# A change to a kernel

A Trainium2 kernel in Tile for eight cores. Each change is traced through the code before it is run; then its result is given, and at the end why.

## The inputs

From the reference program:

~~~python
D_MODEL = 1024
BATCH = 1
SEQ = 1024
DEPTH = 1
HEAD_DIM = 64
NSA_HEADS = 8
NSA_KV = 2
NSA_REP = NSA_HEADS // NSA_KV
RWKV_HEADS = 8
NSA_WIDTH = NSA_HEADS * HEAD_DIM
RWKV_WIDTH = RWKV_HEADS * HEAD_DIM
MIX_WIDTH = NSA_WIDTH + RWKV_WIDTH
KV_WIDTH = NSA_KV * HEAD_DIM
ROPE_DIM = HEAD_DIM // 4
ROPE_THETA = 500000.0
CMP_BLOCK = 32
CMP_STRIDE = 16
CMP_HIDDEN = 256
SEL_BLOCK = 64
SEL_TOPK = 8
WINDOW = 512
Q_BLOCK = 128
DECAY_RANK = 64
ICLR_RANK = 64
RWKV_SHIFT_WIDTH = 3 * RWKV_WIDTH + DECAY_RANK + ICLR_RANK
IN_SIZES = (NSA_WIDTH, KV_WIDTH, KV_WIDTH, KV_WIDTH, KV_WIDTH, KV_WIDTH, KV_WIDTH,
            3 * NSA_HEADS, NSA_WIDTH, RWKV_SHIFT_WIDTH, RWKV_WIDTH)
IN_WIDTH = sum(IN_SIZES)
SCALE = HEAD_DIM ** -0.5
RMS_EPS = 1e-6
GN_EPS = 64e-5
NEG_INF = -1e30
FORCE_BONUS = 1e3
kernel_name = "hymba_nsa_rwkv7_hybrid"
_drawn_inputs = setup_float32
def setup_float32(seed: int = 0) -> dict:
    key = jax.random.key(0)
    ks = jax.random.split(key, 24)
    f32 = jnp.float32
    def nrm(k, shape, scale):
        return jax.random.normal(k, shape, f32) * scale
    L = DEPTH
    return {
        "x": nrm(ks[0], (BATCH, SEQ, D_MODEL), 1.0),
        "norm_g": 1.0 + nrm(ks[1], (L, D_MODEL), 0.05),
        "w_in": nrm(ks[2], (L, D_MODEL, IN_WIDTH), D_MODEL ** -0.5),
        "cmp_pos_k": nrm(ks[3], (L, CMP_BLOCK, HEAD_DIM), 0.1),
        "cmp_w1_k": nrm(ks[4], (L, CMP_BLOCK * HEAD_DIM, CMP_HIDDEN), (CMP_BLOCK * HEAD_DIM) ** -0.5),
        "cmp_w2_k": nrm(ks[5], (L, CMP_HIDDEN, HEAD_DIM), CMP_HIDDEN ** -0.5),
        "cmp_pos_v": nrm(ks[6], (L, CMP_BLOCK, HEAD_DIM), 0.1),
        "cmp_w1_v": nrm(ks[7], (L, CMP_BLOCK * HEAD_DIM, CMP_HIDDEN), (CMP_BLOCK * HEAD_DIM) ** -0.5),
        "cmp_w2_v": nrm(ks[8], (L, CMP_HIDDEN, HEAD_DIM), CMP_HIDDEN ** -0.5),
        "shift_mu": jax.random.uniform(ks[9], (L, RWKV_SHIFT_WIDTH), f32),
        "decay_w0": jax.random.uniform(ks[10], (L, RWKV_WIDTH), f32, -4.0, 1.0),
        "decay_up": nrm(ks[11], (L, DECAY_RANK, RWKV_WIDTH), 0.1 * DECAY_RANK ** -0.5),
        "iclr_a0": nrm(ks[12], (L, RWKV_WIDTH), 0.5),
        "iclr_up": nrm(ks[13], (L, ICLR_RANK, RWKV_WIDTH), 0.5 * ICLR_RANK ** -0.5),
        "k_k": 0.85 + nrm(ks[14], (L, RWKV_WIDTH), 0.05),
        "k_a": 1.0 + nrm(ks[15], (L, RWKV_WIDTH), 0.05),
        "r_k": nrm(ks[16], (L, RWKV_WIDTH), 0.1),
        "gn_w": 1.0 + nrm(ks[17], (L, RWKV_WIDTH), 0.05),
        "gn_b": nrm(ks[18], (L, RWKV_WIDTH), 0.02),
        "w_out": nrm(ks[19], (L, MIX_WIDTH, D_MODEL), MIX_WIDTH ** -0.5),
        "final_g": 1.0 + nrm(ks[20], (D_MODEL,), 0.05),
    }
def setup_float32(seed=0):
    import zlib
    import numpy as np
    out = dict(_drawn_inputs(seed))
    spreads = {}
    factors = {'cmp_pos_k': 8.0,
     'cmp_w1_k': 3.713,
     'cmp_w2_k': 3.753,
     'cmp_pos_v': 6.011,
     'decay_up': 8.0,
     'k_k': 6.378,
     'k_a': 2.952,
     'gn_w': 3.099,
     'gn_b': 7.681}
    for name, (base, spread) in spreads.items():
        noise = np.random.default_rng([zlib.crc32(name.encode()), seed]).standard_normal(out[name].shape)
        drawn = base * np.exp(spread * noise) if base else spread * noise
        out[name] = __import__('jax').numpy.asarray(drawn.astype(out[name].dtype))
    for name, factor in factors.items():
        out[name] = (out[name] * factor).astype(out[name].dtype)
    return out
def setup_inputs():
    return {k: jnp.asarray(v).astype(jnp.bfloat16) for k, v in setup_float32(0).items()}
~~~

## The kernel

This version passes the check below.

~~~python
import numpy as np
import ml_dtypes
import concourse.bass as bass
from concourse import mybir
BF = mybir.dt.bfloat16
F32 = mybir.dt.float32
AF = mybir.ActivationFunctionType
ALU = mybir.AluOpType
AX = mybir.AxisListType
EIGHT = ("core_a", "core_b", "hbm")
GROUPS = [list(range(8))]
NEG = -1e30
RMS_EPS = 1e-6
GN_EPS = 64e-5
def input_shard_spec():
    s = {"x": (None, EIGHT, None), "decay_up": (None, None, EIGHT), "iclr_up": (None, None, EIGHT)}
    for n in ("decay_w0", "iclr_a0", "k_k", "k_a", "r_k", "gn_w", "gn_b"):
        s[n] = (None, EIGHT)
    return s
def _bf(a):
    return np.ascontiguousarray(a).astype(ml_dtypes.bfloat16)
def _rope_rows(pos):
    inv = 500000.0 ** (-np.arange(8, dtype=np.float64) / 8)
    ang = inv[:, None] * pos[None, :].astype(np.float64)
    return np.concatenate([np.cos(ang)] * 2, 0), np.concatenate([np.sin(ang)] * 2, 0)
def _common():
    c = np.zeros((128, 720), np.float32)
    r = np.arange(128)
    d = r % 64
    c[:, 0:128] = np.eye(128)
    t = np.arange(64)
    c[:, 128:192] = d[:, None] < t[None, :]
    c[:, 192:256] = d[:, None] <= t[None, :]
    c[:, 256:320] = d[:, None] == t[None, :]
    bd = (r[:, None] // 64 == r[None, :] // 64).astype(np.float32)
    c[:, 320:448] = bd
    c[:, 448:576] = np.eye(128) - bd / 64
    p = np.zeros((64, 64), np.float32)
    for m in range(8):
        p[m + 8, m] = -1
        p[m, m + 8] = 1
    c[0:64, 576:640] = p
    c[64:128, 640:704] = p
    ci = np.arange(64)[:, None] * 16
    s0 = np.arange(16)[None, :] * 64
    ov = np.clip(np.minimum(ci + 32, s0 + 64) - np.maximum(ci, s0), 0, None) / 32.0
    ov[63] = 0
    c[0:64, 704:720] = ov
    return _bf(c)
PC_W = 512 + 512 + 8 + 4 * 128 + 64
def _percore():
    out = np.zeros((8, 128, PC_W), np.float32)
    for pid in range(8):
        t = pid // 2
        o = out[pid]
        j = np.arange(8)
        i = np.arange(32)
        tok = (128 * j[:, None] + 32 * t + i[None, :]).reshape(-1)
        cs, sn = _rope_rows(tok)
        o[0:64, 0:256] = 1
        o[0:16, 0:256] = cs
        o[0:16, 256:512] = sn
        row = np.arange(128)
        ri = row % 32
        tk = 128 * j[None, :] + 32 * t + ri[:, None]
        c = np.arange(64)
        ok = (16 * c[None, None, :] + 31 <= tk[:, :, None]) & (c[None, None, :] < 63)
        o[:, 512:1024] = np.where(ok, 0, NEG).reshape(128, 512)
        o[:, 1024:1032] = tk >= 31
        k = np.arange(128)
        mN = np.where(k[None, :] <= 32 * t + ri[:, None], 0, NEG)
        fN = np.where(k[None, :] > 32 * t + ri[:, None], 0, NEG)
        o[:, 1032:1160] = mN
        o[:, 1160:1288] = mN.T
        o[:, 1288:1416] = fN
        o[:, 1416:1544] = fN.T
        jq = row // 32
        b = np.arange(16)
        for jj in range(2):
            tok2 = 128 * (4 * jj + jq) + 32 * t + ri
            tb = (tok2 // 64)[:, None]
            val = b[None, :] <= tb
            forced = (b[None, :] == 0) | (b[None, :] == tb) | (b[None, :] == tb - 1)
            o[:, 1544 + 16 * jj:1560 + 16 * jj] = val
            o[:, 1576 + 16 * jj:1592 + 16 * jj] = np.where(val, 1000.0 * forced, -1.0)
    return _bf(out)
def _ktab():
    out = np.zeros((8, 128, 512), np.float32)
    for pid in range(8):
        tok = 128 * pid + np.arange(128)
        cs, sn = _rope_rows(tok)
        o = out[pid]
        o[:, 0:128] = 1
        for g in range(2):
            o[64 * g:64 * g + 16, 0:128] = cs
            o[64 * g:64 * g + 16, 128:256] = sn
        for b in range(16):
            o[64 + b, 256:384] = tok // 64 == b
        o[96, 256:512] = 1
    return _bf(out)
def kernel(tc, ins, outs):
    nc = tc.nc
    V, S, G, T, SY = nc.vector, nc.scalar, nc.gpsimd, nc.tensor, nc.sync
    pid = nc.partition_id()
    grp = pid % 2
    w_in = ins["w_in"][0].rearrange("(t p) c -> p t c", p=128)
    from contextlib import ExitStack
    es = ExitStack()
    pool = es.enter_context(tc.sbuf_pool(name="sb", bufs=1))
    pr = es.enter_context(tc.psum_pool(name="pr", bufs=3))
    pn = es.enter_context(tc.psum_pool(name="pn", bufs=2))
    pf_ = es.enter_context(tc.psum_pool(name="pf", bufs=2))
    p1 = es.enter_context(tc.psum_pool(name="p1", bufs=1))
    hs = [slice(0, 64), slice(64, 128)]
    def sb(name, shape, dt=BF, **k):
        return pool.tile(shape, dt, name=name, **k)
    def R(name, dt=F32, cols=512):
        return pr.tile([128, cols], dt, name=name, tag="r")
    def N(name, dt=F32, cols=512):
        return pn.tile([128, cols], dt, name=name, tag="n")
    N_ = N
    def F_(name, dt=F32, cols=512):
        return pf_.tile([128, cols], dt, name=name, tag="f")
    def exchange(out, inp, **k):
        with tc.collective(replica_groups=GROUPS, shared_outs=[out], sems=1) as cc:
            (r,) = cc.sems
            inc = cc.remote_dma_broadcast_einops(out, inp, remote_sem=r, **k)
            cc.wait_inc(r, inc, acquire=[out])
    S.preload_act_table_set("natural_log_exp_and_others")
    xs = sb("xs", [128, 1024])
    SY.dma_start(out=xs[:], in_=ins["x"][0])
    cm = sb("cm", [128, 720])
    SY.dma_start(out=cm[:], in_=nc.inline_tensor(_common(), name="c_common")[:, :])
    ng = sb("ng", [128, 8])
    SY.dma_start(out=ng[:], in_=ins["norm_g"][0].rearrange("(k p) -> p k", p=128))
    wlow = sb("wlow", [128, 8, 128])
    SY.dma_start(out=wlow[:], in_=w_in[:, :, 3352:3480])
    wrkv = sb("wrkv", [128, 8, 3, 64])
    for k in (1, 0, 2):
        SY.dma_start(out=wrkv[:, :, k, :], in_=w_in[:, :, bass.ds(pid * 64 + 1816 + 512 * k, 64)])
    wkc = sb("wkc", [128, 8, 256])
    SY.dma_start(out=wkc[:], in_=w_in[:, :, 512:768])
    posn = sb("posn", [64, 2, 64])
    for k, n in enumerate("kv"):
        SY.dma_start(out=posn[32 * k:32 * k + 32], in_=ins["cmp_pos_" + n][0].unsqueeze(1).to_broadcast([32, 2, 64]))
    PR = sb("PR", [12, 128])
    def prow(r, n, ap):
        SY.dma_start(out=PR[r:r + n, :].rearrange("o (b d) -> o b d", b=2), in_=ap.unsqueeze(1).to_broadcast([n, 2, 64]))
    prow(0, 3, ins["shift_mu"][0:1, 0:1536].rearrange("o (a b) -> (o a) b", b=512)[:, bass.ds(pid * 64, 64)])
    prow(3, 2, ins["shift_mu"][0:1, 1536:1664].rearrange("o (a b) -> (o a) b", b=64))
    for k, n in enumerate(("decay_w0", "iclr_a0", "k_k", "k_a", "r_k", "gn_w", "gn_b")):
        prow(5 + k, 1, ins[n][0:1, :])
    UP = sb("UP", [128, 2, 64])
    for hf in range(2):
        SY.dma_start(out=UP[hs[hf], 0, :], in_=ins["decay_up"][0])
        SY.dma_start(out=UP[hs[hf], 1, :], in_=ins["iclr_up"][0])
    ident = cm[:, 0:128]
    masksc = cm[:, 128:256]
    I2 = cm[:, 256:320]
    onesbd = cm[:, 320:448]
    cmat = cm[:, 448:576]
    perm = cm[:, 576:704]
    ov = cm[0:64, 704:720]
    ngf = sb("ngf", [128, 8], F32)
    V.tensor_copy(ngf[:], ng[:])
    ss = sb("ss", [128, 1], F32)
    rst = sb("rst", [128, 1], F32)
    xn = sb("xn", [128, 1024], tag="xn")
    eps1 = sb("eps1", [128, 2], F32)
    V.memset(eps1[:, 0:1], RMS_EPS)
    V.memset(eps1[:, 1:2], GN_EPS)
    S.activation(xn[:], xs[:], AF.Square, scale=1.0 / 32, accum_out=ss[:])
    S.activation(rst[:], ss[:], AF.Ln, bias=eps1[:, 0:1])
    S.activation(rst[:], rst[:], AF.Exp, scale=-0.5)
    V.tensor_scalar(xn[:], xs[:], rst[:], None, ALU.mult)
    xmine = sb("xmine", [128, 8, 128])
    for u in range(2):
        xtp = R("xtp", BF, 1024) if u == 0 else N("xtp1", BF, 1024)
        for k in range(4):
            T.transpose(xtp[:, 128 * k:128 * k + 128], xn[:, 512 * u + 128 * k:512 * u + 128 * k + 128], ident)
        if u == 0:
            last_evac = V.tensor_tensor(xmine[:, 0:4], xtp[:, 0:512].rearrange("p (k t) -> p k t", k=4), ng[:, 0:4].unsqueeze(2).to_broadcast([128, 4, 128]), ALU.mult)
        else:
            for k in range(4):
                S.activation(xmine[:, 4 + k], xtp[:, 128 * k:128 * k + 128], AF.Copy, scale=ngf[:, 4 + k:5 + k])
    xT = sb("xT", [128, 8, 8, 128], tag="xT")
    exchange(xT[:], xmine[:], repeat="R p k t -> S p R k t")
    def late(out, in_):
        i = SY.dma_start(out=out, in_=in_)
        tc.add_manual_dep(i.ins, last_evac.ins.name, mybir.DependencyInfo(mybir.DependencyClass.Sync, mybir.DependencyReason.DATA), reason="late")
    KVst = sb("KVst", [128, 4, 2, 386])
    KCst = sb("KCst", [128, 4, 2, 256], tag="KCst")
    KCall = sb("KCall", [128, 65, 32])
    KVall = sb("KVall", [128, 8, 386])
    xq = sb("xq", [128, 8, 8, 32])
    qx = [sb("qa", [128, 8, 4, 32]), sb("qw", [128, 8, 4, 32])]
    G.memset(KVst[:, 0, :, 256:386].rearrange("p g (b d) -> p g b d", b=2)[:, :, :, 64:65], 1.0)
    G.memset(KCall[:, 64, :], 0.0)
    for b in range(2):
        G.memset(qx[b][64:128], 0.0)
    wq = sb("wq", [128, 8, 256])
    late(wq[:], w_in[:, :, bass.ds(grp * 256, 256)])
    w1 = sb("w1", [128, 2, 16, 256], tag="w1")
    w2 = sb("w2", [128, 2, 2, 64])
    for k, n in enumerate("kv"):
        late(w1[:, k], ins["cmp_w1_" + n][0].rearrange("(k p) h -> p k h", p=128))
        late(w2[:, k], ins["cmp_w2_" + n][0].rearrange("(k p) h -> p k h", p=128))
    wkv = sb("wkv", [128, 8, 512], tag="wkv")
    late(wkv[:], w_in[:, :, 768:1280])
    ktd = nc.inline_tensor(_ktab(), name="c_ktab")
    kt_ = sb("kt_", [128, 256])
    late(kt_[:], ktd[bass.ds(pid, 1), :, 0:256].rearrange("o p x -> (o p) x"))
    for g in range(2):
        late(KVst[64:128, 0, g, 0:256], ktd[bass.ds(pid, 1), 64:128, 256:512].rearrange("o p x -> (o p) x"))
    pc = sb("pc", [128, PC_W])
    late(pc[:], nc.inline_tensor(_percore(), name="c_percore")[bass.ds(pid, 1)].rearrange("o p x -> (o p) x"))
    wgl = sb("wgl", [128, 8, 12])
    late(wgl[:], w_in[:, :, bass.ds(grp * 12 + 1280, 12)])
    wgn = sb("wgn", [128, 8, 256])
    late(wgn[:], w_in[:, :, bass.ds(grp * 256 + 1304, 256)])
    wg = sb("wg", [128, 8, 64])
    late(wg[:], w_in[:, :, bass.ds(pid * 64 + 3480, 64)])
    wo = sb("wo", [128, 8, 1024])
    late(wo[:], ins["w_out"][0].rearrange("(k p) n -> p k n", p=128))
    fg = sb("fg", [128, 1024])
    late(fg[:], ins["final_g"][:].partition_broadcast(128))
    prp = R("prp")
    T.matmul(prp[:, 0:12], lhsT=PR[:], rhs=ident[0:12, 0:12], start=True, stop=True)
    P = sb("P", [128, 12], F32)
    V.tensor_copy(P[:], prp[:, 0:12])
    Q = sb("Q", [128, 16], F32)
    V.tensor_scalar(Q[:, 0:5], P[:, 0:5], -1.0, 1.0, ALU.mult, ALU.add)
    V.tensor_scalar(Q[:, 5:7], P[:, 5:7], 0.5, None, ALU.mult)
    V.tensor_scalar(Q[:, 7:8], P[:, 7:8], -1.0, None, ALU.mult)
    V.tensor_scalar(Q[:, 8:9], P[:, 8:9], 0.5, None, ALU.mult)
    V.tensor_scalar(Q[:, 9:10], P[:, 8:9], -0.5, 1.0, ALU.mult, ALU.add)
    rkm = sb("rkm", [128, 128])
    V.tensor_scalar(rkm[:], onesbd, P[:, 9:10], None, ALU.mult)
    def xr(hf, kt):
        return xT[:, 4 * hf:4 * hf + 4, kt, :]
    def proj(wap, name):
        ps = R(name)
        for kt in range(8):
            for hf in range(2):
                T.matmul(ps[hs[hf], :], lhsT=wap(kt), rhs=xr(hf, kt), start=kt == 0, stop=kt == 7)
        return ps
    def shifted(ps, mi, name):
        raw = pool.tile([128, 513], BF, name=name + "_r", tag="raw", bufs=2)
        cur = pool.tile([128, 512], BF, name=name + "_c", tag="cur", bufs=2)
        G.memset(raw[0:64, 0:1], 0.0)
        S.activation(raw[:, 1:513], ps[:], AF.Copy, scale=P[:, mi:mi + 1])
        V.tensor_copy(raw[64:128, 0:1], raw[0:64, 512:513])
        S.activation(cur[:], ps[:], AF.Copy, scale=Q[:, mi:mi + 1])
        t = sb(name, [128, 512])
        V.tensor_tensor(t[:], raw[:, 0:512], cur[:], ALU.add)
        return t
    v3 = lambda ap: ap.rearrange("p (c t) -> p c t", t=64)
    c8 = lambda ap: ap.rearrange("p (c t) -> p c t", c=8)
    st = {}
    def r_proj1():
        wd = shifted(proj(lambda kt: wlow[:, kt, 0:64], "pwd"), 3, "wd")
        ad = shifted(proj(lambda kt: wlow[:, kt, 64:128], "pad"), 4, "ad")
        tw = sb("tw", [128, 512], tag="tw")
        S.activation(tw[:], wd[:], AF.Tanh)
        wpre = R("wpre")
        for hf in range(2):
            T.matmul(wpre[hs[hf], :], lhsT=UP[hs[hf], 0, :], rhs=tw[hs[hf], :], start=True, stop=True)
        th = sb("th", [128, 512], F32, tag="th")
        S.activation(th[:], wpre[:], AF.Tanh, bias=Q[:, 5:6], scale=0.5)
        pk = proj(lambda kt: wrkv[:, kt, 1, :], "pk")
        lw = sb("lw", [128, 512], F32, tag="lw")
        c1 = -0.5 * float(np.exp(-0.5))
        S.activation(lw[:], th[:], AF.Copy, bias=c1, scale=c1)
        rmask = sb("rmask", [128, 512])
        G.memset(rmask[:], 1.0)
        G.memset(v3(rmask[:])[:, :, 0:1], 0.0)
        L = sb("L", [128, 512], F32, tag="L")
        V.tensor_tensor_scan(L[:], rmask[:], lw[:], 0.0, ALU.mult, ALU.add)
        apre = R("apre")
        for hf in range(2):
            T.matmul(apre[hs[hf], :], lhsT=UP[hs[hf], 1, :], rhs=ad[hs[hf], :], start=True, stop=True)
        k0 = shifted(pk, 1, "k0")
        ta = sb("ta", [128, 512])
        S.activation(ta[:], apre[:], AF.Tanh, bias=Q[:, 6:7], scale=0.5)
        L3 = v3(L[:])
        E = sb("E", [128, 8, 65])
        G.memset(E[:, :, 0:1], 1.0)
        S.activation(E[:, :, 1:65], L3, AF.Exp)
        Pn = sb("Pn", [128, 8, 64])
        S.activation(Pn[:], L3, AF.Exp, scale=-1.0)
        PCd = sb("PCd", [128, 8], F32)
        S.activation(PCd[:, 1:8].unsqueeze(2), L3[:, 0:7, 63:64], AF.Exp)
        S.activation(PCd[64:128, 0:1].unsqueeze(2), L3[0:64, 7:8, 63:64], AF.Exp)
        kkn = sb("kkn", [128, 512])
        V.tensor_scalar(kkn[:], k0[:], Q[:, 7:8], None, ALU.mult)
        sq = sb("sq", [128, 512], tag="sq")
        S.activation(sq[:], kkn[:], AF.Square)
        ssp = R("ssp")
        for c in range(8):
            for hf in range(2):
                T.matmul(ssp[hs[hf], c:c + 1], lhsT=sq[hs[hf], 64 * c:64 * c + 64], rhs=onesbd[hs[hf], 64 * hf:64 * hf + 1], start=True, stop=True)
        am = sb("am", [128, 512])
        S.activation(am[:], ta[:], AF.Identity, bias=Q[:, 9:10], scale=Q[:, 8:9])
        kp = sb("kp", [128, 512])
        V.tensor_tensor(kp[:], k0[:], am[:], ALU.mult)
        na = sb("na", [128, 512])
        V.tensor_scalar(na[:], ta[:], -0.5, -0.5, ALU.mult, ALU.add)
        V.tensor_tensor(na[:], na[:], kkn[:], ALU.mult)
        SC = sb("SC", [128, 8], F32)
        V.tensor_scalar(SC[:], ssp[:, 0:8], 1e-24, None, ALU.max)
        V.reciprocal(SC[:], SC[:])
        b0 = na
        AR = sb("AR", [128, 8, 2, 64], tag="AR")
        V.tensor_tensor(AR[:, :, 0, :], v3(kkn[:]), E[:, :, 0:64], ALU.mult)
        BK = sb("BK", [128, 8, 2, 64], tag="BK")
        for hf in range(2):
            V.tensor_tensor(BK[hs[hf], :, hf, :], v3(b0[:])[hs[hf]], Pn[hs[hf]], ALU.mult)
            V.tensor_tensor(BK[hs[hf], :, 1 - hf, :], v3(kp[:])[hs[hf]], Pn[hs[hf]], ALU.mult)
        st.update(E=E, AR=AR, BK=BK, kp=kp, PCd=PCd, SC=SC)
    def r_proj2():
        E, AR, kp = st["E"], st["AR"], st["kp"]
        r0 = shifted(proj(lambda kt: wrkv[:, kt, 0, :], "pr"), 0, "r0")
        V.tensor_tensor(AR[:, :, 1, :], v3(r0[:]), E[:, :, 1:65], ALU.mult)
        v0 = shifted(proj(lambda kt: wrkv[:, kt, 2, :], "pv"), 2, "v0")
        rk = sb("rk", [128, 512])
        G.tensor_tensor(rk[:], r0[:], kp[:], ALU.mult)
        st.update(v0=v0, rk=rk)
    def r_scores():
        AR, BK, v0 = st["AR"], st["BK"], st["v0"]
        SCT = sb("SCT", [128, 16, 128])
        for u in range(2):
            for q in range(2):
                ps = R("sct")
                for cc in range(4):
                    T.matmul(ps[:, 128 * cc:128 * cc + 128], lhsT=BK[hs[q], 4 * u + cc].rearrange("p a t -> p (a t)"), rhs=AR[hs[q], 4 * u + cc].rearrange("p a t -> p (a t)"), start=True, stop=True)
                c = 8 * q + 4 * u
                V.tensor_tensor(SCT[:, c:c + 4, :], ps[:].rearrange("p (c t) -> p c t", c=4), masksc.unsqueeze(1).to_broadcast([128, 4, 128]), ALU.mult)
        natBK = sb("natBK", [128, 16, 64])
        for q in range(2):
            ps = R("nbk")
            for cc in range(8):
                T.matmul(ps[:, 64 * cc:64 * cc + 64], lhsT=BK[hs[q], cc].rearrange("p a t -> p (a t)"), rhs=I2[hs[q]], start=True, stop=True)
            S.activation(natBK[:, 8 * q:8 * q + 8, :], c8(ps[:]), AF.Copy)
        ZV = sb("ZV", [128, 16, 64])
        ps = R("vn")
        for cc in range(8):
            for q in range(2):
                T.matmul(ps[hs[1 - q], 64 * cc:64 * cc + 64], lhsT=v0[hs[q], 64 * cc:64 * cc + 64], rhs=I2[hs[q]], start=True, stop=True)
        for q in range(2):
            S.activation(ZV[hs[1 - q], 8 * q:8 * q + 8, :], c8(ps[hs[1 - q], :]), AF.Copy)
        st.update(SCT=SCT, natBK=natBK, ZV=ZV)
    def r_inv():
        SCT = st["SCT"]
        NFs = {}
        N0 = sb("N0", [128, 8, 64], tag="Np0")
        for q in range(2):
            V.tensor_tensor(N0[hs[q]], SCT[hs[q], 8 * q:8 * q + 8, 0:64], st["SC"][hs[q]].unsqueeze(2).to_broadcast([64, 8, 64]), ALU.mult)
        ps = R("an")
        for cc in range(8):
            for q in range(2):
                T.matmul(ps[hs[q], 64 * cc:64 * cc + 64], lhsT=N0[hs[q], cc, :], rhs=I2[hs[q]], start=True, stop=True)
        An = sb("A0", [128, 8, 64], tag="A0")
        S.activation(An[:], c8(ps[:]), AF.Copy)
        F = sb("F0", [128, 8, 64], tag="F0")
        V.tensor_tensor(F[:], N0[:], I2.unsqueeze(1).to_broadcast([128, 8, 64]), ALU.add)
        Np = N0
        for lev in range(1, 7):
            if lev < 6:
                pq_ = R("pq_")
                for cc in range(8):
                    for q in range(2):
                        T.matmul(pq_[hs[q], 64 * cc:64 * cc + 64], lhsT=An[hs[q], cc, :], rhs=Np[hs[q], cc, :], start=True, stop=True)
                pa2 = R("pa2")
                for cc in range(8):
                    for q in range(2):
                        T.matmul(pa2[hs[q], 64 * cc:64 * cc + 64], lhsT=Np[hs[q], cc, :], rhs=An[hs[q], cc, :], start=True, stop=True)
                Np2 = sb("N%d" % lev, [128, 8, 64], tag="Np%d" % (lev % 3))
                S.activation(Np2[:], c8(pq_[:]), AF.Copy)
                An2 = sb("A%d" % lev, [128, 8, 64], tag="A%d" % (lev % 3))
                V.tensor_copy(An2[:], c8(pa2[:]))
            if lev > 1:
                pf = R("pf")
                for cc in range(8):
                    for q in range(2):
                        T.matmul(pf[hs[q], 64 * cc:64 * cc + 64], lhsT=An[hs[q], cc, :], rhs=F[hs[q], cc, :], start=True, stop=True)
                F2 = sb("F%d" % lev, [128, 8, 64], tag="F%d" % (lev % 3))
                V.tensor_tensor(F2[:], c8(pf[:]), F[:], ALU.add)
                F = F2
            if lev < 6:
                Np, An = Np2, An2
        st["F"] = F
    bs = lambda c: hs[c // 8]
    def r_wz():
        SCT, ZV, AR, natBK, F = st["SCT"], st["ZV"], st["AR"], st["natBK"], st["F"]
        X = sb("X", [128, 8, 128], tag="X")
        px = R("px")
        for cc in range(8):
            for q in range(2):
                T.matmul(px[hs[q], 64 * cc:64 * cc + 64], lhsT=AR[hs[q], cc, 0, :], rhs=I2[hs[q]], start=True, stop=True)
        S.activation(X[:, :, 0:64], c8(px[:]), AF.Copy)
        pv_ = R("pakv")
        for cc in range(8):
            for q in range(2):
                c = 8 * q + cc
                T.matmul(pv_[hs[q], 64 * cc:64 * cc + 64], lhsT=SCT[hs[1 - q], c, 0:64], rhs=ZV[hs[1 - q], c, :], start=True, stop=True)
        S.activation(X[:, :, 64:128], c8(pv_[:]), AF.Copy)
        st["X"] = X
    def r_chain_prep():
        SCT, ZV, AR, natBK, F, X = st["SCT"], st["ZV"], st["AR"], st["natBK"], st["F"], st["X"]
        Wt = sb("Wt", [128, 8, 64])
        for u in range(2):
            pz = R("pz")
            pz3 = pz[:].rearrange("p (c t) -> p c t", c=4)
            for cc in range(4):
                for q in range(2):
                    T.matmul(pz3[hs[q], cc, :], lhsT=F[hs[q], 4 * u + cc, :], rhs=X[hs[q], 4 * u + cc, :], start=True, stop=True)
            scb = st["SC"][:, 4 * u:4 * u + 4].unsqueeze(2).to_broadcast([128, 4, 64])
            V.tensor_tensor(Wt[:, 4 * u:4 * u + 4], pz3[:, :, 0:64], scb, ALU.mult)
            for q in range(2):
                V.tensor_tensor(ZV[hs[q], 8 * q + 4 * u:8 * q + 4 * u + 4, :], pz3[hs[q], :, 64:128], scb[hs[q]], ALU.mult)
        pm = R("pm")
        for cc in range(8):
            for q in range(2):
                T.matmul(pm[hs[q], 64 * cc:64 * cc + 64], lhsT=Wt[hs[q], cc, :], rhs=natBK[hs[q], 8 * q + cc, :], start=True, stop=True)
        MT = sb("MT", [128, 8, 64])
        V.tensor_tensor(MT[:], c8(pm[:]), I2.unsqueeze(1).to_broadcast([128, 8, 64]), ALU.add)
        pm2 = R("pm2")
        for cc in range(8):
            for q in range(2):
                T.matmul(pm2[hs[q], 64 * cc:64 * cc + 64], lhsT=Wt[hs[q], cc, :], rhs=SCT[hs[q], 8 * q + cc, 64:128], start=True, stop=True)
        QT = sb("QT", [128, 8, 64])
        V.tensor_tensor(QT[:], c8(pm2[:]), AR[:, :, 1, :], ALU.add)
        hp = p1.tile([128, 512], F32, name="hp")
        first = {}
        def fst(key):
            f = key not in first
            first[key] = 1
            return f
        hp3 = c8(hp[:])
        for c in range(15):
            d = c + 1
            T.matmul(hp3[bs(d), d % 8, :], lhsT=natBK[:, c, :], rhs=ZV[:, c, :], start=fst(("h", d // 8)), stop=c == 0, skip_group_check=True)
        H = sb("H", [128, 8, 64])
        st.update(MT=MT, QT=QT, H=H, hp3=hp3, fst=fst)
    def r_chain(lo, hi):
        MT, H, hp3, PCd = st["MT"], st["H"], st["hp3"], st["PCd"]
        SCT, ZV = st["SCT"], st["ZV"]
        for c in range(lo, hi):
            if c > 0:
                V.tensor_scalar(H[bs(c), c % 8, :], hp3[bs(c), c % 8, :], PCd[bs(c), c % 8:c % 8 + 1], None, ALU.mult)
                if c < 15:
                    d = c + 1
                    T.matmul(hp3[bs(d), d % 8, :], lhsT=MT[bs(c), c % 8, :], rhs=H[bs(c), c % 8, :], start=False, stop=True, skip_group_check=True)
    def r_out():
        QT, H = st["QT"], st["H"]
        yt = R("yt")
        yt3 = c8(yt[:])
        st["yt"] = yt
        SCT, ZV = st["SCT"], st["ZV"]
        for c in range(16):
            T.matmul(yt3[bs(c), c % 8, :], lhsT=ZV[:, c, :], rhs=SCT[:, c, 64:128], start=st["fst"](("y", c // 8)), stop=c == 0, skip_group_check=True)
        for c in range(1, 16):
            T.matmul(yt3[bs(c), c % 8, :], lhsT=H[bs(c), c % 8, :], rhs=QT[bs(c), c % 8, :], start=False, stop=True, skip_group_check=True)
    def r_gate():
        v0, rk = st["v0"], st["rk"]
        pg = proj(lambda kt: wg[:, kt, :], "pg")
        tg = sb("tg", [128, 512])
        S.activation(tg[:], pg[:], AF.Tanh, scale=0.5)
        gh = sb("gh", [128, 512])
        S.activation(gh[:], pg[:], AF.Copy, scale=0.5)
        g2 = sb("g2", [128, 512])
        V.scalar_tensor_tensor(g2[:], tg[:], 1.0, gh[:], ALU.add, ALU.mult)
        rkp = R("rkp")
        T.matmul(rkp[:], lhsT=rkm[:], rhs=rk[:], start=True, stop=True)
        bv = sb("bv", [128, 512])
        V.tensor_tensor(bv[:], rkp[:], v0[:], ALU.mult)
        G1 = sb("G1", [128, 512])
        V.tensor_scalar(bv[:], bv[:], P[:, 11:12], None, ALU.add)
        V.tensor_tensor(bv[:], bv[:], g2[:], ALU.mult)
        V.tensor_scalar(G1[:], g2[:], P[:, 10:11], None, ALU.mult)
        st.update(bv=bv, G1=G1)
    def r_gn():
        yb = sb("yb", [128, 512], tag="tw")
        S.activation(yb[:], st["yt"][:], AF.Copy)
        pyc = R("pyc")
        T.matmul(pyc[:], lhsT=cmat, rhs=yb[:], start=True, stop=True)
        ysq = sb("ysq", [128, 512], tag="sq")
        S.activation(ysq[:], pyc[:], AF.Square)
        pvr = R("pvr")
        T.matmul(pvr[:], lhsT=onesbd, rhs=ysq[:], start=True, stop=True)
        rg = sb("rg", [128, 512], F32, tag="th")
        S.activation(rg[:], pvr[:], AF.Ln, bias=eps1[:, 1:2], scale=1.0 / 64)
        S.activation(rg[:], rg[:], AF.Exp, scale=-0.5)
        V.tensor_tensor(rg[:], pyc[:], rg[:], ALU.mult)
        yn = sb("yn", [128, 512], tag="b0")
        V.tensor_tensor(yn[:], rg[:], st["G1"][:], ALU.mult)
        mixR = sb("mixR", [64, 8, 128], tag="lw")
        for hf in range(2):
            V.tensor_tensor(mixR[:, 4 * hf:4 * hf + 4, :].rearrange("p s t -> p (s t)"), yn[hs[hf], :], st["bv"][hs[hf], :], ALU.add)
        rR = sb("rR", [64, 8, 128])
        exchange(rR[:], mixR[:], rearrange="R p S f -> S p R f")
        st["rR"] = rR
    def n_kc():
        posP = sb("posP", [128, 2, 2, 8, 2])
        pp = N("pp")
        T.matmul(pp[:, 0:64], lhsT=posn[:].rearrange("p b d -> p (b d)"), rhs=ident[0:64, 0:64], start=True, stop=True)
        V.tensor_copy(posP[:].rearrange("p k x s b -> p (k x s b)"), pp[:, 0:64])
        pkc = N("pkc")
        for s in range(2):
            for kt in range(8):
                T.matmul(pkc[:, 128 * s:128 * s + 128], lhsT=wkc[:, kt, 128 * s:128 * s + 128], rhs=xmine[:, kt, :], start=kt == 0, stop=kt == 7)
        src = pkc[:, 0:256].rearrange("p (k u s b) -> p k u s b", k=2, u=8, b=2)
        dst = KCst[:, 0].rearrange("p g (u k x s) -> p g x k u s", u=8, k=2, x=2)
        for g in range(2):
            for b in range(2):
                for x in range(2):
                    V.tensor_tensor(dst[hs[b], g, x], src[hs[g], :, :, :, b], posP[hs[g], :, x, :, b].unsqueeze(2).to_broadcast([64, 2, 8, 8]), ALU.add)
        S.activation(KCst[:, 1:4].rearrange("p t g f -> p t (g f)"), KCst[:, 0].rearrange("p g f -> p (g f)").unsqueeze(1).to_broadcast([128, 3, 512]), AF.Copy)
        exchange(KCall[:, 0:64].rearrange("p (r u) f -> p r (u f)", r=8), KCst[:].rearrange("p t g f -> p (t g) f"), rearrange="R p S f -> S p R f")
    def n_kv():
        pks = N("pks")
        for s in range(2):
            for kt in range(8):
                T.matmul(pks[:, 128 * s:128 * s + 128], lhsT=wkv[:, kt, 256 * s:256 * s + 128], rhs=xmine[:, kt, :], start=kt == 0, stop=kt == 7)
        kraw = sb("kraw", [128, 256])
        S.activation(kraw[:], pks[:, 0:256], AF.Copy)
        pvv = N("pvv")
        for kt in range(8):
            T.matmul(pvv[:, 0:256], lhsT=xmine[:, kt, :], rhs=wkv[:, kt, :].rearrange("p (a b) -> p a b", b=128)[:, 1::2], start=kt == 0, stop=kt == 7)
        S.activation(KVst[:, 0, :, 256:386].rearrange("p g (b d) -> p g b d", b=2)[:, :, :, 0:64], pvv[:, 0:256].rearrange("p (b g d) -> p g b d", b=2, g=2), AF.Copy)
        pkp = N("pkp")
        T.matmul(pkp[:, 0:256], lhsT=perm, rhs=kraw[:], start=True, stop=True)
        t2 = sb("t2", [128, 256])
        V.tensor_tensor(t2[:].rearrange("p (s t) -> p s t", s=2), pkp[:, 0:256].rearrange("p (s t) -> p s t", s=2), kt_[:, 128:256].unsqueeze(1).to_broadcast([128, 2, 128]), ALU.mult)
        V.tensor_tensor(kraw[:].rearrange("p (s t) -> p s t", s=2), kraw[:].rearrange("p (s t) -> p s t", s=2), kt_[:, 0:128].unsqueeze(1).to_broadcast([128, 2, 128]), ALU.mult)
        for g in range(2):
            V.tensor_tensor(KVst[0:64, 0, g, 0:256], kraw[hs[g], :], t2[hs[g], :], ALU.add)
        S.activation(KVst[:, 1:4].rearrange("p t g f -> p t (g f)"), KVst[:, 0].rearrange("p g f -> p (g f)").unsqueeze(1).to_broadcast([128, 3, 772]), AF.Copy)
        exchange(KVall[:], KVst[:].rearrange("p t g f -> p (t g) f"), rearrange="R p S f -> S p R f")
    def n_xq():
        tv = nc.gpsimd.partition_id() // 2
        for kt in range(8):
            G.tensor_copy(xq[:, kt], xT[:, :, kt, bass.ds(tv * 32, 32)])
    def hp_view(ap):
        return ap.rearrange("p (a j i) -> p a j i", a=2, j=8)
    def n_q():
        qc = sb("qc", [64, 8, 4, 32])
        pq = N("pq")
        for a in range(2):
            for kt in range(8):
                T.matmul(pq[:, 256 * a:256 * a + 256], lhsT=wq[:, kt, 128 * a:128 * a + 128], rhs=xq[:, kt].rearrange("p j i -> p (j i)"), start=kt == 0, stop=kt == 7)
        for a in range(2):
            for hb in range(2):
                S.activation(qc[:, :, 2 * a + hb, :], hp_view(pq[:])[hs[hb], a], AF.Copy, scale=0.125)
        qt2 = sb("qt2", [64, 8, 4, 32], tag="qt2")
        qt = sb("qt", [64, 8, 4, 32], tag="qt")
        ctab = pc[0:64, 0:256].rearrange("p (j i) -> p j i", j=8).unsqueeze(2).to_broadcast([64, 8, 4, 32])
        stab = pc[0:64, 256:512].rearrange("p (j i) -> p j i", j=8).unsqueeze(2).to_broadcast([64, 8, 4, 32])
        G.tensor_tensor(qt2[:], qc[:], ctab, ALU.mult)
        for u in range(2):
            pqp = N("pqp")
            T.matmul(pqp[0:64, :], lhsT=perm[0:64, 0:64], rhs=qc[:, 4 * u:4 * u + 4].rearrange("p j h i -> p (j h i)"), start=True, stop=True)
            V.tensor_tensor(qt[:, 4 * u:4 * u + 4], pqp[0:64, :].rearrange("p (j h i) -> p j h i", j=4, h=4), stab[:, 4 * u:4 * u + 4], ALU.mult)
        V.tensor_tensor(qx[1][0:64], qt[:], qt2[:], ALU.add)
        G.tensor_tensor(qx[0][0:64], qt[:], qt2[:], ALU.add)
        st["qc"] = qc
    def n_gates():
        N = F_
        pgn = N("pgn")
        for a in range(2):
            for kt in range(8):
                T.matmul(pgn[:, 256 * a:256 * a + 256], lhsT=wgn[:, kt, 128 * a:128 * a + 128], rhs=xq[:, kt].rearrange("p j i -> p (j i)"), start=kt == 0, stop=kt == 7)
        tgn = sb("tgn", [128, 512])
        S.activation(tgn[:], pgn[:], AF.Tanh, scale=0.5)
        gT = sb("gT", [64, 8, 4, 32])
        for a in range(2):
            for hb in range(2):
                V.scalar_tensor_tensor(gT[:, :, 2 * a + hb, :], hp_view(tgn[:])[hs[hb], a], 1.0, hp_view(pgn[:])[hs[hb], a], ALU.add, ALU.mult)
        pgl = N("pgl")
        for kt in range(8):
            T.matmul(pgl[0:12, 0:256], lhsT=wgl[:, kt, :], rhs=xq[:, kt].rearrange("p j i -> p (j i)"), start=kt == 0, stop=kt == 7)
        glT = sb("glT", [12, 256])
        V.tensor_copy(glT[:], pgl[0:12, 0:256])
        pgt = N("pgt")
        for j in range(8):
            for h in range(4):
                T.matmul(pgt[32 * h:32 * h + 32, 3 * j:3 * j + 3], lhsT=glT[:, 32 * j:32 * j + 32], rhs=ident[0:12, 3 * h:3 * h + 3], start=True, stop=True)
        gat = sb("gat", [128, 8, 3], F32)
        S.activation(gat[:], pgt[:, 0:24].rearrange("p (j x) -> p j x", x=3), AF.Tanh, scale=0.5)
        V.tensor_scalar(gat[:], gat[:], 0.25, 0.25, ALU.mult, ALU.add)
        st.update(gT=gT, gat=gat)
    def n_comp():
        ph = N("ph")
        for i in range(16):
            x, p = i // 8, i % 8
            for k in range(2):
                T.matmul(ph[hs[k], 0:256], lhsT=KCall[:, x:x + 64, 16 * k + i], rhs=w1[:, k, i, :], start=i == 0, stop=i == 15)
        thc = sb("thc", [128, 256])
        S.activation(thc[:], ph[:, 0:256], AF.Tanh, scale=0.5)
        hsil = sb("hsil", [128, 256])
        V.scalar_tensor_tensor(hsil[:], thc[:], 1.0, ph[:, 0:256], ALU.add, ALU.mult)
        pht = N("pht", BF, 1024)
        for x in range(2):
            T.transpose(pht[:, 128 * x:128 * x + 128], hsil[:, 128 * x:128 * x + 128], ident)
        hT = sb("hT", [128, 2, 128])
        V.tensor_copy(hT[:], pht[:, 0:256].rearrange("p (x c) -> p x c", x=2))
        pkc = N("pkc2")
        for x in range(2):
            T.matmul(pkc[0:64, 0:64], lhsT=w2[:, 0, x, :], rhs=hT[:, x, 0:64], start=x == 0, stop=x == 1)
        for x in range(2):
            T.matmul(pkc[0:64, 64:128], lhsT=hT[:, x, 64:128], rhs=w2[:, 1, x, :], start=x == 0, stop=x == 1)
        kvc = sb("kvc", [64, 128])
        S.activation(kvc[:], pkc[0:64, 0:128], AF.Copy, scale=0.5)
        st["kvc"] = kvc
    def n_cmp():
        qc, kvc, gat = st["qc"], st["kvc"], st["gat"]
        psc = N("psc")
        for j in range(8):
            T.matmul(psc[:, 64 * j:64 * j + 64], lhsT=qc[:, j].rearrange("p h i -> p (h i)"), rhs=kvc[:, 0:64], start=j == 0, stop=False, skip_group_check=True)
        T.matmul(psc[:], lhsT=ident, rhs=pc[:, 512:1024], start=False, stop=True, skip_group_check=True)
        mx = sb("mx", [128, 8], F32)
        V.tensor_reduce(mx[:], c8(psc[:]), AX.X, ALU.max)
        V.tensor_scalar(mx[:], mx[:], -1.0, None, ALU.mult)
        sc = sb("sc", [128, 8, 64], F32, tag="qt")
        sm = sb("sm", [128, 8], F32)
        for j in range(8):
            S.activation(sc[:, j], psc[:, 64 * j:64 * j + 64], AF.Exp, bias=mx[:, j:j + 1], accum_out=sm[:, j:j + 1])
        V.reciprocal(sm[:], sm[:])
        V.tensor_tensor(sm[:], sm[:], pc[:, 1024:1032], ALU.mult)
        pcm = sb("pcm", [128, 8, 64])
        V.tensor_tensor(pcm[:], sc[:], sm[:].unsqueeze(2).to_broadcast([128, 8, 64]), ALU.mult)
        ppt = N("ppt", BF, 1024)
        for j in range(8):
            T.transpose(ppt[0:64, 128 * j:128 * j + 128], pcm[:, j, :], ident)
        pT = sb("pT", [64, 8, 128], tag="qt2")
        S.activation(pT[:], ppt[0:64, :].rearrange("p (j r) -> p j r", j=8), AF.Copy)
        pim = N("pim")
        for j in range(8):
            q = slice(32 * (j % 4), 32 * (j % 4) + 32)
            for h in range(4):
                T.matmul(pim[q, 16 * (j // 4):16 * (j // 4) + 16], lhsT=pT[:, j, 32 * h:32 * h + 32], rhs=ov, start=h == 0, stop=h == 3)
        im = sb("im", [128, 2, 16], F32)
        imf = im[:].rearrange("p a b -> p (a b)")
        V.tensor_tensor(imf, pim[:, 0:32], pc[:, 1544:1576], ALU.mult)
        V.tensor_tensor(imf, imf, pc[:, 1576:1608], ALU.add)
        t8 = sb("t8", [128, 2, 8], F32)
        rep = sb("rep", [128, 2, 16], F32)
        for u in range(2):
            V.max(t8[:, u, :], im[:, u, :])
            V.match_replace(rep[:, u, :], t8[:, u, :], im[:, u, :], -1e30)
        sbias = sb("sbias", [128, 2, 16])
        V.tensor_tensor(rep[:], rep[:], im[:], ALU.is_equal)
        V.tensor_scalar(sbias[:], rep[:], NEG, None, ALU.mult)
        psb = N("psb", BF, 1024)
        for u in range(2):
            T.transpose(psb[64:80, 128 * u:128 * u + 128], sbias[:, u, :], ident)
        for u in range(2):
            V.tensor_copy(qx[0][64:80, 4 * u:4 * u + 4], psb[64:80, 128 * u:128 * u + 128].rearrange("p (j i) -> p j i", j=4).unsqueeze(2).to_broadcast([16, 4, 4, 32]))
        poc = N("poc")
        for j in range(8):
            T.matmul(poc[:, 64 * j:64 * j + 64], lhsT=pT[:, j, :], rhs=kvc[:, 64:128], start=True, stop=True)
        oacc = sb("oacc", [128, 8, 64], F32)
        V.tensor_tensor(oacc[:], c8(poc[:]), gat[:, :, 0:1].to_broadcast([128, 8, 64]), ALU.mult)
        st["oacc"] = oacc
    def n_max(b):
        N = F_ if b == 1 else N_
        q = qx[b]
        K = 80 if b == 0 else 64
        mneg = sb("mneg%d" % b, [128, 8, 32])
        G.memset(mneg[:], 0.0)
        mm = sb("mm%d" % b, [128, 2, 8], F32)
        G.memset(mm[:], -3e38)
        for j in range(8):
            lo = 0 if b == 0 else max(0, j - 4)
            l = q[0:K, j].rearrange("p h i -> p (h i)")
            for ci, k0 in enumerate(range(lo, j + 1, 4)):
                k1 = min(j + 1, k0 + 4)
                n = 128 * (k1 - k0)
                far = b == 1 and lo == j - 4 and k0 == lo
                fin = k1 == j + 1
                ps = N("sn")
                T.matmul(ps[:, 0:n], lhsT=l, rhs=KVall[0:K, k0:k1, 128 * b:128 * b + 128], start=True, stop=not fin and not far, skip_group_check=True)
                if far:
                    T.matmul(ps[:, 0:128], lhsT=ident, rhs=pc[:, 1288:1416], start=False, stop=not fin, skip_group_check=True)
                if fin:
                    T.matmul(ps[:, n - 128:n], lhsT=ident, rhs=pc[:, 1032:1160], start=False, stop=True, skip_group_check=True)
                V.tensor_reduce(mm[:, ci, j:j + 1], ps[:, 0:n], AX.X, ALU.max)
        V.tensor_tensor(mm[:, 0, :], mm[:, 0, :], mm[:, 1, :], ALU.max)
        V.tensor_scalar(mneg[:, :, 0:1], mm[:, 0, :].unsqueeze(2), -1.0, None, ALU.mult)
        pmt = N("pmt", BF, 1024)
        for j in range(8):
            T.transpose(pmt[96:128, 128 * j:128 * j + 128], mneg[:, j, :], ident)
        V.tensor_copy(q[96:128].rearrange("p j h i -> p (j h i)"), pmt[96:128, :])
    def n_att(b):
        N = F_ if b == 1 else N_
        qf = qx[b][:].rearrange("p j h i -> p (j h i)")
        PT = []
        off = 0
        PTA = sb("PTA%d" % b, [128, 4608 if b == 0 else 3840], tag="w1" if b == 0 else "wkv")
        for kt in range(8):
            jn = 8 if b == 0 else min(8, kt + 5)
            PT.append(off)
            for j0 in range(kt, jn, 4):
                j1 = min(jn, j0 + 4)
                n = 128 * (j1 - j0)
                near = j0 == kt
                far = b == 1 and kt < 4 and j1 == jn
                ps = N("st")
                T.matmul(ps[:, 0:n], lhsT=KVall[:, kt, 128 * b:128 * b + 128], rhs=qf[:, 128 * j0:128 * j1], start=True, stop=not near and not far, skip_group_check=True)
                if near:
                    T.matmul(ps[:, 0:128], lhsT=ident, rhs=pc[:, 1160:1288], start=False, stop=not far, skip_group_check=True)
                if far:
                    T.matmul(ps[:, n - 128:n], lhsT=ident, rhs=pc[:, 1416:1544], start=False, stop=True, skip_group_check=True)
                S.activation(PTA[:, off:off + n], ps[:, 0:n], AF.Exp)
                off += n
        oat = sb("oat%d" % b, [128, 8, 64], F32)
        for g in range(2):
            po = N("po")
            for jj in range(4):
                j = 4 * g + jj
                lo = 0 if b == 0 else max(0, j - 4)
                for kt in range(lo, j + 1):
                    o = PT[kt] + 128 * (j - kt)
                    T.matmul(po[:, 65 * jj:65 * jj + 65], lhsT=PTA[:, o:o + 128], rhs=KVall[:, kt, 256 + 65 * b:321 + 65 * b], start=kt == lo, stop=kt == j)
            po3 = po[:, 0:260].rearrange("p (j d) -> p j d", j=4)
            rs = sb("rs%d%d" % (b, g), [128, 4, 1], F32)
            V.reciprocal(rs[:], po3[:, :, 64:65])
            V.tensor_tensor(rs[:], rs[:], st["gat"][:, 4 * g:4 * g + 4, b + 1:b + 2], ALU.mult)
            V.tensor_tensor(oat[:, 4 * g:4 * g + 4, :], po3[:, :, 0:64], rs[:].to_broadcast([128, 4, 64]), ALU.mult)
        return oat
    def n_out():
        oacc = st["oacc"]
        V.tensor_tensor(oacc[:], oacc[:], st["ow"][:], ALU.add)
        onat = sb("onat", [128, 8, 64])
        V.tensor_tensor(onat[:], oacc[:], st["os"][:], ALU.add)
        pot = N("pot", BF, 1024)
        for j in range(8):
            T.transpose(pot[0:64, 128 * j:128 * j + 128], onat[:, j, :], ident)
        mixN = sb("mixN", [64, 8, 128], tag="BK")
        V.tensor_tensor(mixN[:].rearrange("p j r -> p (j r)"), pot[0:64, :], st["gT"][:].rearrange("p j h i -> p (j h i)"), ALU.mult)
        rN = sb("rN", [64, 8, 128], tag="AR")
        exchange(rN[:], mixN[:], rearrange="R p S f -> S p R f")
        st["rN"] = rN
    n_kc()
    r_proj1()
    n_xq()
    n_q()
    n_kv()
    r_proj2()
    n_comp()
    r_scores()
    n_gates()
    n_cmp()
    r_inv()
    n_max(0)
    r_wz()
    r_chain_prep()
    r_chain(0, 16)
    r_gate()
    tc.keep_in_program_order(S.preload_act_table_set("natural_log_exp_and_others"))
    st["os"] = n_att(0)
    r_out()
    r_gn()
    n_max(1)
    st["ow"] = n_att(1)
    n_out()
    rN, rR = st["rN"], st["rR"]
    lN = sb("lN", [128, 4, 4, 32])
    lR = sb("lR", [128, 4, 128])
    for hb in range(2):
        V.tensor_copy(lN[hs[hb]], rN[:].rearrange("p (t g) (hp hb i) -> p hb (g hp) t i", t=4, g=2, hp=2, hb=2)[:, hb])
        V.tensor_copy(lR[hs[hb]], rR[:, hb::2, :])
    pos_ = [R("pout0"), N("pout1")]
    for n in range(2):
        for kt in range(8):
            l = lN[:, kt].rearrange("p t i -> p (t i)") if kt < 4 else lR[:, kt - 4, :]
            T.matmul(pos_[n][:], lhsT=l, rhs=wo[:, kt, 512 * n:512 * n + 512], start=kt == 0, stop=kt == 7)
    yo = sb("yo", [128, 1024], F32, tag="KCst")
    for n in range(2):
        V.tensor_tensor(yo[:, 512 * n:512 * n + 512], pos_[n][:], xs[:, 512 * n:512 * n + 512], ALU.add)
    so = sb("so", [128, 1], F32)
    yj = sb("yj", [128, 1024], tag="xn")
    S.activation(yj[:], yo[:], AF.Square, scale=1.0 / 32, accum_out=so[:])
    S.activation(so[:], so[:], AF.Ln, bias=eps1[:, 0:1])
    S.activation(so[:], so[:], AF.Exp, scale=-0.5)
    yf = sb("yf", [128, 1024], tag="L")
    V.scalar_tensor_tensor(yf[:], yo[:], so[:], fg[:], ALU.mult, ALU.mult)
    yall = sb("yall", [128, 8, 1024], tag="xT")
    with tc.collective(replica_groups=GROUPS, shared_outs=[yall[:]], sems=1) as cc:
        (r,) = cc.sems
        inc = cc.remote_dma_broadcast_einops(yall[:], yf[:], remote_sem=r, repeat="R p f -> S p R f")
        cc.wait_inc(r, inc, acquire=[yall[:]])
    SY.dma_start(out=outs[0][0].rearrange("(r p) d -> p r d", p=128), in_=yall[:])
    es.close()
~~~

## The check

Each version is built for the chip and then run in the instruction-level simulator with its race detector on. The run must end, and the outputs must be finite and agree with the reference within bounds. A version can fail by a data race, a semaphore race, a deadlock, NaN or inf, wrong values, a read of memory that it has not written, or a refusal by the build. The simulator fills memory that was never written with NaN and refuses most reads of bytes that still belong to an earlier tile. Tile gives a tile its slot at its first write; tiles of one tag take their slots in the order in which the code first writes them, while other ready work may be reordered; a deadlock over slots is found when the kernel is built. The race detector takes semaphore waits and drains, with what follows from them, as order. Queue order serves between TensorE's matmuls and transposes, except in the row-tile case below; on another engine it does not order a compute instruction's write after an earlier compute instruction's read, whatever the distance. It also counts as data races, when nothing orders them, two engines on one PSUM bank and 32-partition quadrant, reads included; two matmuls from different row tiles of one tiling mode into one bank and quadrant; and two Pool instructions in which different Q7 cores both read or both write the same 16 partitions, the cores being counted from each operand's start partition. A wait on an engine's compute instruction covers its earlier compute instructions. Most reads of SBUF or PSUM bytes last written under another tensor's name are refused, padding included.

## Change 1, to the kernel above

~~~diff
--- before.py
+++ after.py
@@ -2,6 +2,7 @@
 import ml_dtypes
 import concourse.bass as bass
 from concourse import mybir
+from concourse.libnrt import PhysicalAddress, get_dma_mask_from_physical, logical_to_physical_core_id
 BF = mybir.dt.bfloat16
 F32 = mybir.dt.float32
 AF = mybir.ActivationFunctionType
@@ -785,10 +786,20 @@
     S.activation(so[:], so[:], AF.Exp, scale=-0.5)
     yf = sb("yf", [128, 1024], tag="L")
     V.scalar_tensor_tensor(yf[:], yo[:], so[:], fg[:], ALU.mult, ALU.mult)
-    yall = sb("yall", [128, 8, 1024], tag="xT")
+    yall = sb("yall", [128, 7, 1024], tag="xT")
+    SY.dma_start(out=outs[0][0, 0:128, :], in_=yf[:])
     with tc.collective(replica_groups=GROUPS, shared_outs=[yall[:]], sems=1) as cc:
         (r,) = cc.sems
-        inc = cc.remote_dma_broadcast_einops(yall[:], yf[:], remote_sem=r, repeat="R p f -> S p R f")
-        cc.wait_inc(r, inc, acquire=[yall[:]])
-    SY.dma_start(out=outs[0][0].rearrange("(r p) d -> p r d", p=128), in_=yall[:])
+        for arm in tc.SwitchCoreId([mybir.EngineType.Pool]):
+            rank = arm.logical % 8
+            first = arm.logical - rank
+            phys = [logical_to_physical_core_id(first + k, arm.node_id_4, trn_type="TRN2") for k in range(8)]
+            mask = [get_dma_mask_from_physical(ph, phys[0]) for ph in phys]
+            if rank:
+                pa = PhysicalAddress.from_phys(phys[0], node_id=arm.node_id_4)
+                cc.remote_dma(yall[:, rank - 1, :], yf[:], remote_sem=r, pid=pa.pnc, routing_id=pa.rid, dma_engine_mask=mask[rank])
+            else:
+                cc.wait_entry_barrier(synchronizes=[yall[:]])
+                cc.wait_inc(r, sum(bin(m).count("1") for m in mask[1:]), acquire=[yall[:]])
+    SY.dma_start(out=outs[0][0, 128:1024, :].rearrange("(r p) d -> p r d", p=128), in_=yall[:])
     es.close()
~~~

### Trace

1. The hunks, in order.
 - The import adds `PhysicalAddress`, `get_dma_mask_from_physical` and `logical_to_physical_core_id`. It touches no memory.
 - `yall` goes from `[128, 8, 1024]` to `[128, 7, 1024]`, still in tag "xT".
 - A new `SY.dma_start` copies `yf` to `outs[0][0, 0:128, :]` on every core.
 - The broadcast is replaced by a per-core switch on Pool. Ranks 1 to 7 send `yf` to `phys[0]`, and rank 0 waits on semaphore `r`.
 - The last DMA now reads all seven blocks of `yall` into rows 128 to 1023, outside the switch.

2. Does the shape fit its slot? Tag "xT" has `bufs=1`. `xT` is 8·8·128 = 8192 bf16 elements, 16384 bytes a partition. The new `yall` is 7·1024·2 = 14336 bytes, so the slot does not grow. `yall` covers the first 14336 bytes of the old `xT` if both start at the slot's start. No extra space is needed.

3. Are the output rows covered once? Block r of `"(r p) d -> p r d"` with p=128 covers rows 128+128r to 255+128r, for r = 0 to 6. Together with rows 0 to 127 that makes 1024 rows. The two DMAs write disjoint DRAM ranges, so they have no write-write race. Row block k should hold core k's tokens, because `ins["x"]` is split into eight blocks of 128 rows. Rank 1 writes `yall[:, 0, :]`, which goes to rows 128 to 255. Rank 4 writes `yall[:, 3, :]`, which goes to rows 512 to 639. Rank 7 writes `yall[:, 6, :]`, which goes to rows 896 to 1023. On core 0 the placement is right, and its own `yf` fills rows 0 to 127.

4. Is the source `yf` ready and kept? It is a `[128, 1024]` bf16 tile in tag "L", written by `V.scalar_tensor_tensor(yf[:], ...)`. Both the SP DMA and the Pool remote DMA read it afterwards, and nothing writes it later. Two reads do not conflict. The source slice is 1024 elements a partition and so is the destination slice, both bf16, so no cast arises.

5. Does the semaphore count on rank 0 agree? Each sender passes `dma_engine_mask=mask[rank]`, and rank 0 waits for `sum(bin(m).count("1") for m in mask[1:])`. If each participating engine posts one increment, seven senders give exactly that sum. This matches the Trainium skill's page on DMA, by which each engine's last descriptor is a strongly ordered +1 that lands after that engine's data. Whether an excess rule for a completion increment applies lies in `remote_dma`, which is not printed. Within the printed lines both sides use the same mask list, and `mask[0]` is left out of both.

6. Does a sender wait until core 0's slot is free? Core 0's slot held `xT`, read by the projections and by `n_xq`. The rank 0 arm has `cc.wait_entry_barrier(synchronizes=[yall[:]])`, and the collective names `shared_outs=[yall[:]]`. The sending arm has no explicit barrier line. Whether `remote_dma` waits for the entry barrier itself lies in the builder. The printed lines do not decide it, so no fault is charged here.

7. Could the wait on rank 0 hang? The seven senders reach their arm after their own `yf`, which depends on the earlier exchanges that all cores make. Rank 0's wait depends on nothing that a sender in turn awaits from rank 0, apart from readiness. No cycle shows.

8. What writes `yall` on a core other than 0? For rank 1, the only statement in its arm is `cc.remote_dma(yall[:, rank - 1, :], yf[:], ..., pid=pa.pnc, routing_id=pa.rid, ...)`, with `pa` built from `phys[0]`. The bytes written are therefore in core 0's SBUF. Its own `yall` is not a target of any sender, since every sender uses `phys[0]`. Rank 4 and rank 7 run the same line with the same destination core. The `wait_inc(..., acquire=[yall[:]])` stands only in the `else` branch, which ranks 1 to 7 do not run. Nothing else in the printed code writes `yall`.

9. Does a core other than 0 read it? `SY.dma_start(out=outs[0][0, 128:1024, :]..., in_=yall[:])` stands after the `with` block at the function's own level, with no core test around it. Cores 1 to 7 run it and read all 128·7·1024 elements of `yall`. The last writer of those bytes on such a core is the first collective, `exchange(xT[:], xmine[:], repeat="R p k t -> S p R k t")`, under the name `xT`. The old broadcast filled every core's `yall`, and the removed `wait_inc` ran on every core. The change takes away both on seven cores.

10. Could the builder's bookkeeping close this? At trace time the `shared_outs` entry and the rank 0 arm give the tile a writer, so the build sees a written tile and orders the last DMA after it. That satisfies allocation and ordering. It puts no bytes into core 1's memory. At run time the tile's bytes on core 1 still belong to `xT`, which is the refused kind of read. It would not show as NaN, because the bytes were written once, with finite normalised activations.

11. If that read were let through, what would core 1 output? Rows 0 to 127 would receive core 1's own `yf`, which is the answer for rows 128 to 255, and the remaining rows would receive old `xT` values. Those copies would be finite and wrong wherever the check compares them. If only core 0's output is compared and the stale read is not seen, the result on core 0 is right by steps 3 and 5. The printed lines do not state which cores' outputs are compared.

12. Weighing. The stale read of step 9 is certain on every schedule on seven of eight cores, and it is met before any output comparison. Wrong values on those cores come second. The sender's barrier in step 6 is only an open point. The forecast is a refused read of `yall` bytes that still hold `xT`. The main doubt is whether the simulator treats `shared_outs` as written on every core.

Verdict before the run: it reads memory that it has not written, or goes out of bounds (chance of passing: 27 in 100).

### Result

The version read memory that it had not written, or went out of bounds.

~~~text
concourse.bass_interp.WorkerFailure: Worker process crashed during simulation: 3 (exit code 1), 4 (exit code 1), 5 (exit code 1), 7 (exit code 1)
Worker 3 raised RuntimeError: Attempt to read data for sbuf tensor yall_1728 (id: 158) accessed memory that's potentially conflicting with
- xT_177 (line 117, id: 21)
(The other workers' errors are in this exception's `raised`, and on stderr.)
~~~

## Trying a fix

Step 9 found this fault. On worker 3 the sbuf tensor `yall_1728`, id 158, is read over bytes that still belong to `xT_177`, id 21: the unconditional last `SY.dma_start` on a sending core. Workers 4, 5 and 7 also crashed; their texts are not shown. The read belongs in rank 0's arm.

~~~diff
--- before.py
+++ after.py
@@ -802,4 +802,4 @@
                 cc.wait_entry_barrier(synchronizes=[yall[:]])
                 cc.wait_inc(r, sum(bin(m).count("1") for m in mask[1:]), acquire=[yall[:]])
-    SY.dma_start(out=outs[0][0, 128:1024, :].rearrange("(r p) d -> p r d", p=128), in_=yall[:])
+                G.dma_start(out=outs[0][0, 128:1024, :].rearrange("(r p) d -> p r d", p=128), in_=yall[:])
     es.close()
~~~

Only rank 0, whose `yall` is filled by seven senders, now reads it. A dependent inside an arm waits for that arm's count, so the DMA follows the arrivals. It is issued from Pool because the switch covers only Pool. Rows 128 to 1023 stay unwritten on the other cores, which fails if their outputs are compared. The senders' readiness and the mask count, perhaps hidden until now, are the other risks. Chance of passing: 66 in 100.

The patched version passed the check.

The run confirms that reading `yall` only in rank 0's arm ends the refusal; the patched version was not run on a chip. It cures the fault: the read is gone where no sender delivers, and the gather to core 0 stays whole. The copy moves from SP to Pool. The forecast's risk for outputs of the other cores did not show. `SY.dma_start(out=outs[0][0, 0:128, :], in_=yf[:])` still runs on every core and puts the wrong block there on cores 1 to 7; the check does not object to it.

## Why change 1 failed

The deciding rule is the check's: most reads of SBUF or PSUM bytes last written under another tensor's name are refused, this DMA's read of `yall` among them.

In the passing kernel the broadcast filled all eight blocks of `yall` on every core, and `cc.wait_inc` with `acquire=[yall[:]]` held the last DMA until they had arrived.

A chip would read finite `xT` values there, and core 0's result is not touched by that read. As the patched version leaves rows 128 to 1023 unwritten on cores 1 to 7 and passes, likely only core 0's output counts, and only the checker objects.

The trace in hindsight. The forecast was right, by the right cause: step 9 decided it, with step 8 showing that no sender targets cores 1 to 7. Two details are false. Step 1, "rank 0 waits on semaphore `r`", repeated in steps 5 and 7: `cc.wait_inc` only declares a coming count, and the last DMA, which reads `yall`, waits for it. Step 9, "the removed `wait_inc` ran on every core": it executed nothing there; it held later reads of `yall`.

Step 12's doubt about `shared_outs` is settled: it does not count as a write on every core. Step 11's second fault, wrong rows on cores 1 to 7, remains in the patched version, with rows 128 to 1023 unwritten and the core's own `yf` in rows 0 to 127, so those rows likely are not compared. Step 6 rested on the unprinted `remote_dma`; change 1's result does not settle it, but the patched version has the same sends and passed with the race detector on, so no race was found there.

To carry over. When a broadcast to all cores becomes sends to one core, check for every other core who writes the receive tile before any read of it that still runs there, above all where the tile reuses another tile's slot.
